# A change to a kernel

A Trainium2 kernel in Tile. Each change is traced through the code before it is run; then its result is given, and at the end why.

## The inputs

From the reference program:

~~~python
D_MODEL = 1024
BATCH = 1
SEQ = 1024
DEPTH = 2
GRID_W = 64
N_MIXERS = 2
NA_HEADS = 16
NA_HEAD_DIM = D_MODEL // NA_HEADS
NA_KH = 8
NA_KW = 16
DA_HEADS = 8
DA_HEAD_DIM = D_MODEL // (2 * DA_HEADS)
Q_BLOCK = 128
T5_BUCKETS = 32
T5_MAX_DIST = 128
D_FF = 2816
CONV_WIDTH = 3
PLE_DIM = 256
N_NORMS = 5
N_A_LAYERS = (DEPTH + 1) // 2
N_B_LAYERS = DEPTH // 2
EPS = 1e-6
kernel_name = "hybrid_natten_diffattn_convglu_encoder"
_drawn_inputs = setup_inputs
def setup_inputs(seed: int = 0) -> dict:
    key = jax.random.key(seed)
    ks = jax.random.split(key, 20)
    f32 = jnp.float32
    D, F = D_MODEL, D_FF
    nrm = lambda k, s: jax.random.normal(k, s, f32)
    return {
        'x': nrm(ks[0], (BATCH, SEQ, D)),
        'p': nrm(ks[1], (DEPTH, BATCH, SEQ, PLE_DIM)),
        'norm_g': 1.0 + 0.05 * nrm(ks[2], (DEPTH, N_NORMS, D)),
        'na_w_qkv': nrm(ks[3], (N_A_LAYERS, D, 3 * D)) * D ** -0.5,
        'na_rpb': 0.1 * nrm(ks[4], (N_A_LAYERS, NA_HEADS, 2 * NA_KH - 1, 2 * NA_KW - 1)),
        'na_w_o': nrm(ks[5], (N_A_LAYERS, D, D)) * D ** -0.5,
        'da_w_qkv': nrm(ks[6], (N_B_LAYERS, D, 3 * D)) * D ** -0.5,
        'da_lambda': 0.1 * nrm(ks[7], (N_B_LAYERS, 4, DA_HEAD_DIM)),
        'da_subln_g': 1.0 + 0.05 * nrm(ks[8], (N_B_LAYERS, 2 * DA_HEAD_DIM)),
        'da_w_o': nrm(ks[9], (N_B_LAYERS, D, D)) * D ** -0.5,
        't5_table': 0.1 * nrm(ks[10], (T5_BUCKETS, DA_HEADS)),
        'ffn_w_in': nrm(ks[11], (DEPTH, D, 2 * F)) * D ** -0.5,
        'ffn_conv_w': nrm(ks[12], (DEPTH, CONV_WIDTH, F)) * CONV_WIDTH ** -0.5,
        'ffn_conv_b': 0.02 * nrm(ks[13], (DEPTH, F)),
        'ffn_w_out': nrm(ks[14], (DEPTH, F, D)) * F ** -0.5,
        'ple_w_gate': nrm(ks[15], (DEPTH, D, D)) * D ** -0.5,
        'ple_w_proj': nrm(ks[16], (DEPTH, PLE_DIM, D)) * PLE_DIM ** -0.5,
    }
def setup_inputs(seed=0):
    import zlib
    import numpy as np
    out = dict(_drawn_inputs(seed))
    spreads = {}
    factors = {'t5_table': 3.679, 'ffn_conv_b': 3.834}
    for name, (base, spread) in spreads.items():
        noise = np.random.default_rng([zlib.crc32(name.encode()), seed]).standard_normal(out[name].shape)
        drawn = base * np.exp(spread * noise) if base else spread * noise
        out[name] = __import__('jax').numpy.asarray(drawn.astype(out[name].dtype))
    for name, factor in factors.items():
        out[name] = (out[name] * factor).astype(out[name].dtype)
    return out
~~~

## The kernel

This version passes the check below. Parts that the changes do not touch are left out, as marked.

~~~python
import math
from contextlib import ExitStack
import concourse.bass as bass
import concourse.tile as tile
from concourse import mybir
from concourse._compat import with_exitstack
F32 = mybir.dt.float32
F32R = mybir.dt.float32r
AF = mybir.ActivationFunctionType
ALU = mybir.AluOpType
PSUM = bass.MemoryType.PSUM
DRAM = bass.MemoryType.DRAM
P = 128
D = 1024
SEQ = 1024
NT = SEQ // P
KT = D // P
ROWS = 16
NB = 8
CI = 8
KEYS = 3 * P
N_HEADS = 16
D_HEADS = 8
FT = 22
PK = 2
EPS = 1e-6
LAMBDA_INIT = 0.8 - 0.6 * math.exp(-0.3)
RPITCH = 31
CW = 31 * RPITCH
RW = 1440
FW = 2 * SEQ - 1
TW = FW - P + 1
BIG = 1e30
class Trunk:
    def __init__(self, ctx, tc, ins, out, taps=None):
        self.ctx, self.tc, self.nc = ctx, tc, tc.nc
        self.i, self.out, self.taps = ins, out, taps or {}
        pool = lambda name, bufs, **k: ctx.enter_context(tc.tile_pool(name=name, bufs=bufs, reuse_waits="tile", **k))
        self.const = pool("const", 1)
        self.small = pool("small", 4)
        self.raw = pool("raw", 3)
        self.ws = pool("ws", 4)
        self.r1 = pool("r1", 4)
# ... lines 44 to 48 left out
    def uid(self, s):
        self.n += 1
        return f"{s}_{self.n}"
    def page(self, pool, tag, shape=(P, D), dt=F32, **k):
        return pool.tile(list(shape), dt, tag=tag, name=self.uid(tag), **k)
    def col(self, tag):
        return self.small.tile([P, 1], F32, tag=tag, name=self.uid(tag))
    def bank(self, pool=None):
        return (pool or self.tr).tile([P, 512], F32, tag="b1", name=self.uid("b1"))
    def scratch(self, name, shape):
        if name in self.taps:
            return self.taps[name]
        return self.dram.tile(list(shape), F32, tag=name, name=name)
    def split(self, src, hi, lo, scale=None):
        nc = self.nc
        if scale is None:
            nc.scalar.activation(hi, src, AF.Copy)
            nc.vector.tensor_tensor(out=lo, in0=src, in1=hi.bitcast(F32), op=ALU.subtract)
        else:
            nc.scalar.activation(hi, src, AF.Copy, scale=scale)
            nc.vector.scalar_tensor_tensor(
                out=lo, in0=src, scalar=scale, in1=hi.bitcast(F32), op0=ALU.mult, op1=ALU.subtract
            )
    def load_split(self, src, shape=(P, D), dst=None, scale=None):
        raw = self.page(self.raw, "raw", shape)
        self.nc.sync.dma_start(raw, src)
        if dst is None:
            hi, lo = self.page(self.ws, "ws", shape, F32R), self.page(self.ws, "ws", shape, F32R)
        else:
            hi, lo = dst
        self.split(raw, hi, lo, scale)
        return hi, lo
    def mm3(self, out, sta, mov, first, last, onto=False):
        mm = self.nc.tensor.matmul
        mm(out, sta[0], mov[0], start=first, stop=False, skip_group_check=onto)
        mm(out, sta[0], mov[1], start=False, stop=False, skip_group_check=onto)
        mm(out, sta[1], mov[0], start=False, stop=last, skip_group_check=onto)
    def rstd(self, src, junk, width, scale=1.0, tag="ss"):
        nc = self.nc
        ss = self.col(tag)
        nc.scalar.activation(junk, src, AF.Square, scale=scale, accum_out=ss)
        return self.rstd_of(ss, width)
    def rstd_of(self, ss, width):
        nc = self.nc
        nc.vector.tensor_scalar(out=ss, in0=ss, scalar1=1.0 / width, scalar2=EPS, op0=ALU.mult, op1=ALU.add)
        nc.gpsimd.tensor_tensor(out=ss, in0=ss, in1=self.mhalf, op=ALU.pow)
        return ss
    def normed(self, x, h, g=None, tag="ss"):
        r = self.rstd(x, h, D, tag=tag)
        if g is None:
            self.nc.vector.tensor_scalar_mul(h, x, r)
        else:
            self.nc.vector.scalar_tensor_tensor(out=h, in0=x, scalar=r, in1=g, op0=ALU.mult, op1=ALU.mult)
    def transposed(self, h, put, pool=None, groups=(0, 1)):
        for g in groups:
            t = self.bank(pool)
            for k in range(4):
                c = (4 * g + k) * P
                self.nc.tensor.transpose(t[:, k * P : k * P + P], h[:, c : c + P], self.ident)
            put(g, t.rearrange("p (k t) -> p k t", k=4))
    def bcast(self, pool, tag, row, **k):
        t = self.page(pool, tag, **k)
        self.nc.sync.dma_start(t, row.partition_broadcast(P))
        return t
    def rows_of(self, ap, t, blocked):
        if blocked:
            return ap.rearrange("(r c i) d -> c r i d", r=ROWS, c=NB)[t]
        return ap[t * P : t * P + P]
    def constants(self):
        nc, c = self.nc, self.const
        self.ident = c.tile([P, P], F32, tag="ident", name="ident")
        nc.sync.dma_start(self.ident, self.i["c_ident"])
        self.mhalf = c.tile([P, 1], F32, tag="mhalf", name="mhalf")
        nc.vector.memset(self.mhalf, -0.5)
    def late_constants(self):
        nc, c = self.nc, self.const
        self.convw = c.tile([P, 2, 4, FT], F32, tag="convw", name="convw")
        nc.sync.dma_start(self.convw, self.i["conv"])
        self.g4 = c.tile([P, 2, KT], F32, tag="g4", name="g4")
        nc.sync.dma_start(self.g4, self.i["g4"])
        self.subg = c.tile([P, 1], F32, tag="subg", name="subg")
        nc.sync.dma_start(self.subg, self.i["subln"])
        nc.vector.tensor_scalar_mul(self.subg, self.subg, 1.0 - LAMBDA_INIT)
    def lam(self):
        nc, c = self.nc, self.const
        lam = self.page(self.raw, "raw", (P, 4, 64))
        nc.sync.dma_start(lam, self.i["da_lambda"].rearrange("a b -> (a b)").partition_broadcast(P).rearrange("p (a b) -> p a b", a=4))
        e = []
        for k in range(2):
            s = c.tile([P, 1], F32, tag=f"lams{k}", name=f"lams{k}")
# ... lines 139 to 145 left out
        self.neglam = c.tile([P, 1], F32, tag="neglam", name="neglam")
# ... lines 147 to 149 left out
    def hT_pages(self, pool, tag):
        hi = [self.page(pool, tag, (P, 4, SEQ), F32R) for _ in range(2)]
        lo = [self.page(pool, tag, (P, 4, SEQ), F32R) for _ in range(2)]
        return hi, lo
    def put_hT(self, hT, t, unblock=False):
        def put(g, ps):
            hi, lo = hT[0][g], hT[1][g]
            if unblock:
                v = lambda a: a.rearrange("p k (r c i) -> p k r c i", r=ROWS, c=NB)[:, :, :, t, :]
                self.split(ps.rearrange("p k (r i) -> p k r i", r=ROWS), v(hi), v(lo))
            else:
                self.split(ps, hi[:, :, t * P : t * P + P], lo[:, :, t * P : t * P + P])
        return put
    def hT_of(self, hT, kt, sl):
        return hT[0][kt // 4][:, kt % 4, sl], hT[1][kt // 4][:, kt % 4, sl]
    def proj(self, w, hT, dst, tb, a=0, b=512):
        for kt in range(KT):
            self.mm3(
                dst[:, a:b], (w[0][:, kt, :], w[1][:, kt, :]), self.hT_of(hT, kt, slice(tb * 512 + a, tb * 512 + b)),
                kt == 0, kt == KT - 1,
            )
            yield
    def project(self, w, hT, dst, tb, a=0, b=512):
        for _ in self.proj(w, hT, dst, tb, a, b):
            pass
    def wblock(self, src):
        return self.load_split(src, (P, KT, P))
    def first_weights(self, layer):
        W = self.i["qkv"][layer]
        return self.wblock(W[KT]), self.wblock(W[0]), []
    def qkv_stream(self, layer, hT, x, first, mid):
        nc = self.nc
        W = self.i["qkv"][layer]
# ... lines 183 to 185 left out
        for j in range(KT):
            A = self.page(self.r2, "r2", (P, 4, SEQ), F32R)
            B = self.page(self.r2, "r2", (P, 4, SEQ), F32R)
            Q, KH, KL = [A[:, 0], A[:, 1]], [A[:, 2], A[:, 3]], [B[:, 0], B[:, 1]]
# ... lines 190 to 234 left out
            if layer == 0:
                v = B[:, 2:4].rearrange("p a (t m w) -> p (a t) m w", t=4, m=2)
                def put(g, t):
                    o, t = v[:, 4 * g : 4 * g + 4], t.rearrange("p k (m w) -> p k m w", m=2)
                    self.split(t, o[:, :, :, 0:64], o[:, :, :, 64:128])
            else:
                v = self.page(x, "v", (P, KT, P))
                def put(g, t):
                    nc.scalar.activation(v[:, 4 * g : 4 * g + 4], t, AF.Copy)
            vT = self.page(self.raw, "raw")
# ... lines 245 to 255 left out
            if j + 1 < KT:
                wq = self.wblock(W[j + 1])
            def values(j=j, v=v, vT=vT, put=put):
                self.transposed(vT, put, groups=(1,))
                self.v[2 * j + 1] = v
# ... lines 261 to 263 left out
        yield from self.first_out(layer)
    def begin(self, stream):
        self.stream, self.qk, self.v, self.credit = stream, {}, {}, 0.0
    def tick(self, part):
        self.credit += part * 48 / 8
        while self.credit >= 1:
            self.credit -= 1
            if self.stream is not None:
                self.stream = None if next(self.stream, self) is self else self.stream
    def need(self, made, j):
        while j not in made:
            self.tick(8 / 48)
    def drain(self):
        while self.stream is not None:
            self.tick(8 / 48)
    def na_bias(self, x, h):
        nc = self.nc
        R = self.skew[h % 2]
# ... lines 282 to 284 left out
        S = self.page(x, "shift", (P, 16, RPITCH), bufs=1)
        o = 15 * RPITCH + 7
        nc.sync.dma_start(S.rearrange("p a b -> p (a b)")[:, 0 : CW - o], R[:, o:CW])
        B = self.page(x, "bias", (P, 896))
# ... lines 289 to 293 left out
    def softmax_pre(self, s, bias, e):
        nc = self.nc
        mn = self.col("mn")
        nc.vector.tensor_tensor_reduce(
            out=e, in0=s, in1=bias, scale=1.0, scalar=3e38, op0=ALU.add, op1=ALU.min, accum_out=mn
        )
        sm = self.col("sum")
        nc.scalar.activation(e, e, AF.Exp, bias=mn, scale=-1.0, accum_out=sm)
        return sm
    def na_scores(self, x, n):
# ... lines 304 to 306 left out
        Q, KH, KL = self.qk[j]
        if g == 0:
            self.bias = self.na_bias(x, 2 * j + m)
        E = self.page(x, "E", (P, 2, KEYS))
        first = []
        for u in range(2):
# ... lines 313 to 317 left out
            s = self.ps.tile([P, 512], F32, tag="s", name=self.uid("s"))
# ... lines 319 to 331 left out
    def na_turn(self, x, n, g):
        E, first, blocks = self.chunk[n][:3]
        if g == 0:
            self.chunk[n] += tuple(self.page(x, a, (P, 6 * P), F32R, bufs=3) for a in ("Ahi", "Alo"))
        hi, lo = self.chunk[n][3:]
        t = self.bank()
        part = blocks[4 * g : 4 * g + 4]
        for i, (kb, u) in enumerate(part):
            ka = (kb - first[u]) * P
            self.nc.tensor.transpose(t[:, i * P : i * P + P], E[:, u, ka : ka + P], self.ident)
        w = slice(4 * g * P, (4 * g + len(part)) * P)
        self.split(t[:, : len(part) * P], hi[:, w], lo[:, w])
    def na_values(self, x, n, oT):
        nc = self.nc
        j, m, g = n // 8, n // 4 % 2, n % 4
        V = self.v[2 * j]
        _, _, blocks, hi, lo = self.chunk.pop(n)
        if g % 2 == 0:
            self.o = self.av.tile([P, 512], F32, tag="av", name=self.uid("av"))
        o = self.o
        steps = [(2 * g, 0, 2, 0), (2 * g + 1, 0, 2, 2)] + [(kb, u, 1, 4 + i) for i, (kb, u) in enumerate(blocks[4:])]
        for i, (kb, u, w, at) in enumerate(steps):
# ... lines 354 to 369 left out
    def na(self, hT, oT, first, mid):
        nc = self.nc
        N = 4 * N_HEADS
        with self.tc.tile_pool(name="xa0", bufs=2, reuse_waits="tile") as x, \
# ... lines 374 to 379 left out
            for k in range(2):
                R = self.dram.tile([P, RW], F32, tag=f"skew{k}", name=f"skew{k}")
# ... lines 382 to 405 left out
    def da_tables(self):
# ... lines 407 to 409 left out
        tab = self.const.tile([32, D_HEADS], F32, tag="t5", name="t5")
# ... lines 411 to 417 left out
        F = self.dram.tile([D_HEADS, FW], F32, tag="t5f", name="t5f")
        nc.sync.dma_start(F, f)
        W = FW + P
        self.skewed = []
        for h in range(D_HEADS):
            R = self.dram.tile([P, W], F32, tag=f"t5s{h}", name=f"t5s{h}")
# ... lines 424 to 426 left out
    def da_scores(self, x, n, m):
# ... lines 428 to 430 left out
        Q, KH, KL = self.qk[h]
# ... lines 432 to 434 left out
        s = self.ps.tile([P, 1024], F32, tag="s", name=self.uid("s"))
        q = Q[m][:, t * P : t * P + P]
        for half in range(2):
# ... lines 438 to 446 left out
        w, r0 = self.chunk[n]
# ... lines 448 to 452 left out
    def da_turn(self, x, n, g):
        nc = self.nc
        w, r0 = self.chunk[n][:2]
# ... lines 456 to 463 left out
        if g == 0:
            nc.scalar.activation(wT[:, 0:4], t, AF.Copy)
        else:
            nc.vector.tensor_copy(wT[:, 4:8], t)
    def da_values(self, x, n):
        nc = self.nc
        V = self.v[2 * (n // NT)]
        _, r0, wT = self.chunk[n]
        b = self.bank()
        o = b[:, :P]
        for k in range(KT):
            nc.tensor.matmul(o, wT[:, k], V[:, k], start=k == 0, stop=k == KT - 1)
        os = self.page(x, "os", (P, P))
        r = self.rstd(o, os, P, scale=r0)
        nc.vector.tensor_scalar(out=os, in0=o, scalar1=r0, scalar2=r, op0=ALU.mult, op1=ALU.mult)
        self.chunk[n] = b, os
    def da_out(self, x, n, oT):
        nc = self.nc
        h, t = n // NT, n % NT
        b, os = self.chunk.pop(n)
        tr = b[:, P : 2 * P]
        nc.tensor.transpose(tr, os, self.ident)
        cols = slice(t * P, t * P + P)
        if h == D_HEADS - 1:
            if t == 0:
                self.opage = self.page(self.raw, "raw")
            nc.scalar.activation(self.opage[:, cols], tr, AF.Copy, scale=self.subg)
        else:
            ot = self.page(x, "ot", (P, P))
            nc.scalar.activation(ot, tr, AF.Copy, scale=self.subg)
            nc.sync.dma_start(oT[h][:, cols], ot)
    def da(self, hT, oT, first, mid):
        N = NT * D_HEADS
        with self.tc.tile_pool(name="xa1", bufs=2, reuse_waits="tile") as x, \
# ... lines 498 to 524 left out
    def psum(self, name, bufs):
        return self.tc.tile_pool(name=self.uid("ps" + name), bufs=bufs, space=PSUM, reuse_waits="tile")
    def resident(self, pool, tag, src, scale=None, beside=None, at=KT):
        hi = [self.page(pool, tag, (P, 4, D), F32R) for _ in range(2)]
        lo = [self.page(pool, tag, (P, 4, D), F32R) for _ in range(2)]
        for kt in range(KT):
            if kt == at:
                beside()
            self.load_split(src[kt * P : kt * P + P], dst=(hi[kt // 4][:, kt % 4], lo[kt // 4][:, kt % 4]),
                            scale=None if scale is None else scale[:, kt : kt + 1])
        return [(hi[kt // 4][:, kt % 4], lo[kt // 4][:, kt % 4]) for kt in range(KT)]
    def times(self, out, sta, mov, first=True):
        for _ in self.times_steps(out, sta, mov, first):
            pass
    def times_steps(self, out, sta, mov, first=True, last=True):
        mm = self.nc.tensor.matmul
        n = len(sta)
        for k, ((sh, sl), (wh, wl)) in enumerate(zip(sta, mov)):
            for z, (a, b) in enumerate(((sh, wh), (sh, wl), (sl, wh))):
                for half in range(len(out)):
                    w = slice(half * 512, half * 512 + 512)
                    mm(out[half], a, b[:, w], start=first and k + z == 0, stop=last and k == n - 1 and z == 2)
                if z == 0:
                    yield
            yield
    def out_part(self, layer, t):
        raw = self.page(self.raw, "raw", (P, KT - 1, P))
        self.nc.sync.dma_start(raw, self.oT[layer][: KT - 1, :, t * P : t * P + P].rearrange("j p t -> p j t"))
        hi, lo = self.page(self.ws, "ws", (P, KT, P), F32R), self.page(self.ws, "ws", (P, KT, P), F32R)
        self.split(raw, hi[:, : KT - 1], lo[:, : KT - 1])
        return hi, lo
    def first_out(self, layer):
        src = self.i[("na_w_o", "da_w_o")[layer]]
        parts = []
        self.W = self.resident(self.r1, "r1", src, None, lambda: parts.extend(self.out_part(layer, 0)), (5, 7)[layer])
        hi, lo = parts
        m = [self.bank(self.pj), self.bank(self.pj)]
        yield
        yield from self.times_steps(m, [(hi[:, k], lo[:, k]) for k in range(KT - 1)], self.W[: KT - 1], last=False)
        self.out0 = hi, lo, m
    def mix_out(self, layer, x_in, x1, begin):
        nc = self.nc
        sub = ALU.subtract
        X = {k: self.page(self.r2, "r2", (P, 2, 4, 512), F32R) for k in ("B11", "T2", "B21", "T1")}
        with self.tc.tile_pool(name=f"xb{layer}", bufs=2, reuse_waits="tile") as x, self.psum("m", 2) as pm:
            g1 = self.bcast(x, "g1", self.i["norm_g"][layer, 1], bufs=1)
            g2 = self.bcast(x, "g2", self.i["norm_g"][layer, 2], bufs=1)
            b12, b21, b22 = (self.page(x, k, (P, 4, 512), bufs=1) for k in ("B12", "B21", "B22"))
            W, last = self.W, self.opage
            def load(t):
                hi, lo = self.out0[:2] if t == 0 else self.out_part(layer, t)
                self.split(last[:, t * P : t * P + P], hi[:, KT - 1], lo[:, KT - 1])
                xi = self.page(x, "x")
                nc.sync.dma_start(xi, self.rows_of(x_in, t, layer == 0))
                return hi, lo, xi
            def of(a, t):
                if layer == 0:
                    return a.rearrange("p k (r c i) -> p k r c i", r=ROWS, c=NB // 2)[:, :, :, t % 4, :]
                return a[:, :, t % 4 * P : t % 4 * P + P]
            def both(k, t):
                hi, lo = X[k][:, 0], X[k][:, 1]
                return of(hi, t), of(lo, t)
            tt = nc.vector.tensor_tensor
            def put(t):
                def of_group(g, ps):
                    if layer == 0:
                        ps = ps.rearrange("p k (r i) -> p k r i", r=ROWS)
                    if t < 4:
                        hi, lo = both(("B11", "B21")[g], t)
                        nc.scalar.activation(hi, ps, AF.Copy)
                        tt(out=lo, in0=ps, in1=hi.bitcast(F32), op=sub)
                        if g == 1:
                            nc.scalar.activation(of(b21, t), ps, AF.Copy)
                    elif g == 0:
                        hi, lo = both("B11", t)
                        tt(out=of(b12, t), in0=ps, in1=hi.bitcast(F32), op=sub)
                        tt(out=of(b12, t), in0=of(b12, t), in1=lo.bitcast(F32), op=sub)
                        self.split(of(b12, t), *both("T1", t))
                    else:
                        nc.scalar.activation(of(b22, t), ps, AF.Copy)
                        tt(out=of(b12, t), in0=of(b22, t), in1=of(b12, t), op=sub)
                        self.split(of(b12, t), *both("T2", t))
                        on = nc.gpsimd.tensor_tensor
                        on(out=of(b21, t), in0=of(b21, t), in1=of(b12, t), op=sub)
                        for a in both("B11", t):
                            on(out=of(b12, t), in0=of(b12, t), in1=a.bitcast(F32), op=sub)
                return of_group
            ready = [load(0), load(1)]
            hs = []
            for t in range(NT):
                hi, lo, xi = ready.pop(0)
                part = [(hi[:, k], lo[:, k]) for k in range(KT)]
                h = self.page(x, "h")
                if t == 0:
                    m = self.out0[2]
                    self.times(m, part[KT - 1 :], W[KT - 1 :], first=False)
                else:
                    m = pm.tile([P, D], F32, tag="m", name=self.uid("m"))
                    m = [m[:, :512], m[:, 512:]]
                    self.times(m, part, W)
                ss = [self.col("ss"), self.col("sy")]
                for half in range(2):
                    nc.scalar.activation(h[:, half * 512 : half * 512 + 512], m[half], AF.Square, accum_out=ss[half])
                nc.vector.tensor_tensor(out=ss[0], in0=ss[0], in1=ss[1], op=ALU.add)
                r = self.rstd_of(ss[0], D)
                for half in range(2):
                    w = slice(half * 512, half * 512 + 512)
                    nc.vector.scalar_tensor_tensor(
                        out=h[:, w], in0=m[half], scalar=r, in1=g1[:, w], op0=ALU.mult, op1=ALU.mult
                    )
                nc.vector.tensor_tensor(out=xi, in0=h, in1=xi, op=ALU.add)
                nc.sync.dma_start(self.rows_of(x1, t, layer == 0), xi)
                self.normed(xi, h, g2)
                hs.append(h)
                if t + 2 < NT:
                    ready.append(load(t + 2))
                if t > 0:
                    self.transposed(hs[t - 1], put(t - 1))
            begin(layer, X)
            self.transposed(hs[-1], put(NT - 1))
            for k, a in (("T3", b12), ("B22", b22), ("T4", b21)):
                X[k] = self.page(self.r1, "r1", (P, 2, 4, 512), F32R)
                self.split(a, X[k][:, 0], X[k][:, 1])
        return X
    def weights_of(self, layer, f):
        raw = []
        for b in (f, FT + f):
            w = self.page(self.raw, "raw", (P, KT, P))
            self.nc.sync.dma_start(w, self.i["w_in"][layer][b])
            raw += [w[:, :4], w[:, 4:]]
        return dict(zip(("A11", "A12", "A21", "A22"), raw))
    def operand(self, src, pool=None):
        o = self.page(self.ws, "ws", (P, 2, 4, P), F32R) if pool is None else self.page(pool, "wa", (P, 2, 4, P), F32R, bufs=5)
        self.split(src, o[:, 0], o[:, 1])
        return o
    def product(self, ps, o, X, first):
        for k in range(4):
            self.mm3(ps, (o[:, 0, k], o[:, 1, k]), (X[:, 0, k], X[:, 1, k]), first and k == 0, k == 3, not first)
    def gate_begun(self, layer, X):
        A = [self.weights_of(layer, 0), None]
        o = [[self.operand(A[0]["A11"]), self.operand(A[0]["A12"])]]
        A[1] = self.weights_of(layer, 1)
        o.append([self.operand(A[1]["A11"]), self.operand(A[1]["A12"])])
        self.begun = []
        self.spare = self.page(self.r1, "r1", (P, 8, 512))
        for f in range(2):
            ps, p1 = self.bank(self.pj), self.spare[:, 4 + f]
            self.product(ps, o[f][0], X["B11"], True)
            self.nc.scalar.activation(p1, ps, AF.Copy)
            self.begun.append((A[f], ps, p1))
        for f in range(2):
            self.product(self.begun[f][1], o[f][1], X["B21"], False)
    def gated(self, layer, X, spill):
        nc = self.nc
        sub, add = ALU.subtract, ALU.add
        cw = lambda k, f: self.convw[:, layer, k, f : f + 1]
        S, Z = self.spare[:, :4].rearrange("p s (k n) -> p s k n", k=4), self.spare[:, 4:]
        def halves(c):
            if layer == 0:
                v = c.rearrange("p (r h j) -> p h r j", r=ROWS, h=2)
                return [v[:, n] for n in range(2)]
            return [c[:, :512], c[:, 512:]]
        def wide(a):
            return a.rearrange("p (r j) -> p r j", r=ROWS) if layer == 0 else a
        def taps(c, g, n, f):
            def tap(out, src, k):
                nc.vector.scalar_tensor_tensor(out=out, in0=src, scalar=cw(k, f), in1=out, op0=ALU.mult, op1=add)
            if layer == 1:
                if n == 0:
# ... lines 694 to 698 left out
                return
            rows = lambda a, k: a.rearrange("p (r j) -> p r j", j=k)
            if n == 0:
                tap(rows(c, 64)[:, :, 1:33], rows(g, 32), 0)
                tap(rows(c, 64)[:, 0, 0:31], rows(g, 32)[:, 0, 1:32], 2)
                tap(rows(c[:, 63:1023], 64)[:, :, 0:32], rows(g, 32)[:, 1:], 2)
            else:
                tap(rows(c[:, 33:993], 64)[:, :, 0:32], rows(g, 32)[:, :15], 0)
                tap(rows(c, 64)[:, 15, 33:64], rows(g, 32)[:, 15, 0:31], 0)
                tap(rows(c, 64)[:, :, 31:63], rows(g, 32), 2)
        with self.tc.tile_pool(name=f"xd{layer}", bufs=1, reuse_waits="tile") as y, \
             self.psum("c", 2) as pc:
            for f in range(FT):
                A, pa, p1 = self.begun[f] if f < 2 else (self.weights_of(layer, f), None, None)
                if pa is None:
                    o1 = self.operand(A["A11"])
                tt = nc.gpsimd.tensor_tensor
                tt(out=S[:, 0], in0=A["A21"], in1=A["A22"], op=add)
                tt(out=S[:, 1], in0=S[:, 0], in1=A["A11"], op=sub)
                tt(out=S[:, 2], in0=A["A11"], in1=A["A21"], op=sub)
                tt(out=S[:, 3], in0=A["A12"], in1=S[:, 1], op=sub)
                wa = lambda src: self.operand(src, y)
                s2 = wa(S[:, 1])
                if pa is None:
                    o2 = self.operand(A["A12"])
                s1, s3, s4, a22 = wa(S[:, 0]), self.operand(S[:, 2]), wa(S[:, 3]), wa(A["A22"])
                pcf = self.bank(pc)
                if pa is None:
                    pa, p1 = self.bank(self.pj), self.page(y, "p1", (P, 512), bufs=2)
                    self.product(pa, o1, X["B11"], True)
                    nc.scalar.activation(p1, pa, AF.Copy)
                    self.product(pcf, s2, X["T2"], True)
# ... lines 731 to 764 left out
                nc.sync.dma_start(spill["A12"][p], c[:, t1])
                nc.sync.dma_start(spill["A22"][p], c[:, t2])
                tt(out=Z[:, 0], in0=even[:, t2], in1=c[:, t2], op=add)
                tt(out=Z[:, 1], in0=Z[:, 0], in1=even[:, t1], op=sub)
                tt(out=Z[:, 2], in0=even[:, t1], in1=even[:, t2], op=sub)
                tt(out=Z[:, 3], in0=c[:, t1], in1=Z[:, 1], op=sub)
                for n, k in enumerate(("S1", "S2", "S3", "S4")):
                    nc.sync.dma_start(spill[k][p], Z[:, n])
    def mixed(self, layer, f_acc, spill, ps):
        nc = self.nc
        sub, add = ALU.subtract, ALU.add
        NP = FT // 2
        w = self.i["ffn_w_out"][layer].rearrange("(n k p) d -> p n k d", k=2, p=P)
        pages = [self.page(self.r2, "r2", (P, 2, 4, 512)) for _ in range(4)]
        rings = [self.page(self.r1, "r1", (P, 2, 2, 2, 512), F32R) for _ in range(2)]
        pages += [self.page(self.r1, "r1", (P, 2, 4, 512)) for _ in range(2)]
        loaded = set()
        self.turns = 0
        def quadrant(n, q):
            c = min(2, NP - 2 * n)
            if (n, q) not in loaded:
                loaded.add((n, q))
                src = w[:, 2 * n : 2 * n + c, q // 2, q % 2 * 512 : q % 2 * 512 + 512]
                nc.sync.dma_start(pages[n][:, :c, q], src)
            return pages[n][:, :c, q]
        def product(ps, key, mov, first):
            for n in range((NP + 1) // 2):
                c = min(2, NP - 2 * n)
                at = self.turns % 2
                self.turns += 1
                raw = self.page(self.raw, "raw", (P, 2, 512))
                nc.sync.dma_start(raw[:, :c], spill[key][2 * n : 2 * n + c].rearrange("n p t -> p n t"))
                sta, b = rings[0][:, at], rings[1][:, at]
                self.split(raw[:, :c], sta[:, 0, :c], sta[:, 1, :c])
                self.split(mov(n), b[:, 0, :c], b[:, 1, :c])
                for i in range(c):
                    for t in range(4):
                        s = slice(t * P, t * P + P)
                        self.mm3(ps[t], (sta[:, 0, i, s], sta[:, 1, i, s]), (b[:, 0, i], b[:, 1, i]),
                                 first and n + i == 0, 2 * n + i == NP - 1, not first)
                    yield
        def over(n, q, a, b):
            out = quadrant(n, q)
            nc.vector.tensor_tensor(out=out, in0=quadrant(n, a), in1=quadrant(n, b), op=sub)
            return out
        def whole(*a):
            for _ in product(*a):
                pass
        one, two = [self.bank(ps) for _ in range(4)], [self.bank(k) for k in (self.pj, self.pj, self.tr, self.tr)]
        c11, c12 = [f_acc[t][:, :512] for t in range(4)], [f_acc[t][:, 512:] for t in range(4)]
        c21, c22 = [f_acc[t][:, :512] for t in range(4, 8)], [f_acc[t][:, 512:] for t in range(4, 8)]
        whole(one, "A11", lambda n: quadrant(n, 0), True)
        for t in range(4):
            nc.scalar.activation(c21[t], one[t], AF.Copy)
        whole(one, "A12", lambda n: quadrant(n, 2), False)
        for t in range(4):
            nc.scalar.activation(c11[t], one[t], AF.Copy)
        whole(two, "S1", lambda n: over(n, 0, 1, 0), True)
        for t in range(4):
            nc.scalar.activation(c22[t], two[t], AF.Copy)
        whole(two, "S4", lambda n: quadrant(n, 3), False)
        for t in range(4):
            nc.vector.tensor_tensor(out=c12[t], in0=two[t], in1=c21[t], op=add)
            nc.gpsimd.tensor_tensor(out=c22[t], in0=c22[t], in1=c21[t], op=add)
        one = [self.bank(ps) for _ in range(4)]
        whole(one, "S2", lambda n: over(n, 0, 3, 0), True)
        for t in range(4):
            nc.vector.tensor_tensor(out=c12[t], in0=one[t], in1=c12[t], op=add)
        whole(one, "S3", lambda n: over(n, 1, 3, 1), False)
        for t in range(4):
            nc.vector.tensor_tensor(out=c22[t], in0=one[t], in1=c22[t], op=add)
        yield
        yield from product(one, "A22", lambda n: over(n, 2, 2, 0), False)
        for t in range(4):
            nc.vector.tensor_tensor(out=c21[t], in0=one[t], in1=c21[t], op=add)
    def embed(self, layer, f_acc, x, x1, x3, product):
        nc = self.nc
        last = layer == 1
        next(product)
        hT = None if last else self.hT_pages(self.r1, "r1")
        g3 = self.bcast(x, "g3", self.i["norm_g"][layer, 3])
        g0 = None if last else self.bcast(x, "g0", self.i["norm_g"][layer + 1, 0])
        rows = [slice(t * P, t * P + P) for t in range(NT)]
        h, part, e = [None] * NT, [None] * NT, [None] * NT
        def residual(t):
            f = f_acc[t]
            xi = self.page(self.raw, "raw")
            nc.sync.dma_start(xi, x1[rows[t]])
            h[t] = self.page(x, "h", bufs=2)
            r = self.rstd(f, h[t], D)
            nc.vector.scalar_tensor_tensor(out=f, in0=f, scalar=r, in1=g3, op0=ALU.mult, op1=ALU.mult)
            nc.vector.tensor_tensor(out=f, in0=f, in1=xi, op=ALU.add)
            self.normed(f, h[t])
        def turn(t):
            hi, lo = part[t] = [self.page(self.ws, "ws", (P, KT, P), F32R) for _ in range(2)]
            self.transposed(h[t], lambda g, ps: self.split(ps, hi[:, 4 * g : 4 * g + 4], lo[:, 4 * g : 4 * g + 4]))
        def gate(t, o):
            f = f_acc[t]
            e[t] = self.page(self.raw, "raw")
            nc.sync.dma_start(e[t], self.pp[layer][rows[t]])
            for w in (slice(0, 512), slice(512, D)) if last and t == NT - 1 else (slice(0, D),):
                nc.scalar.activation(o[:, w], o[:, w], AF.Sigmoid)
                nc.vector.tensor_tensor(out=e[t][:, w], in0=e[t][:, w], in1=o[:, w], op=ALU.mult)
                nc.vector.tensor_tensor(out=f[:, w], in0=f[:, w], in1=e[t][:, w], op=ALU.add)
                nc.sync.dma_start(x3[rows[t]][:, w], f[:, w])
            if not last:
                self.normed(f, e[t], g0, tag="sx")
        def to_next(t, groups=(0, 1)):
            self.transposed(e[t], self.put_hT(hT, t), self.pj if t < NT - 2 else None, groups)
        def mid(k):
            if k >= KT - 2:
                to_next(NT - 1, (k - KT + 2,))
        residual(0)
        residual(1)
        for n, _ in enumerate(product):
            if n == 3:
                turn(0)
        W = self.resident(self.r2, "r2", self.i["ple_w_gate"][layer], self.g4[:, layer])
        yield
        with self.psum("g", 2) as pg:
            for t in range(NT):
                if t + 1 < NT:
                    turn(t + 1)
                o = pg.tile([P, D], F32, tag="g", name=self.uid("g"))
                hi, lo = part[t]
                sta = [(hi[:, k], lo[:, k]) for k in range(KT)]
                if last and t == NT - 1:
                    for half in (slice(0, 512), slice(512, D)):
                        self.times((o[:, half],), sta, [(a[:, half], b[:, half]) for a, b in W])
                else:
                    self.times((o[:, :512], o[:, 512:]), sta, W)
                gate(t, o)
                if t + 2 < NT:
                    residual(t + 2)
                if t > 0 and not last:
                    to_next(t - 1)
        yield hT, mid
# ... lines 902 to 921 left out
    def enter(self, hT):
        nc = self.nc
        hs = [self.page(self.r2, "r2", (P, 4, D)) for _ in range(2)]
        with self.tc.tile_pool(name="xe", bufs=1, reuse_waits="tile") as x:
            turn = lambda u, groups=(0, 1): self.transposed(hs[u // 4][:, u % 4], self.put_hT(hT, u), groups=groups)
            begun = []
            def begin(w):
                ps = self.bank(self.pj)
                self.project(w, hT, ps, 0, 0, 256)
                begun.append((ps, 256))
            for t in range(NT):
                xi = self.page(x, "x", bufs=NT)
                nc.sync.dma_start(xi, self.rows_of(self.i["x"], t, True))
                if t == 0:
                    g0 = self.bcast(x, "g0", self.i["norm_g"][0, 0])
                h = hs[t // 4][:, t % 4]
                self.normed(xi, h, g0)
                if t == 1:
                    wk, wq, _ = self.first_weights(0)
                if t == 3:
                    turn(0), turn(1), begin(wk), turn(2), begin(wq), turn(3)
            first = wk, wq, begun
        def mid(k):
            turn(4 + k // 2, (k % 2,))
        return first, mid
    def run(self):
# ... lines 948 to 956 left out
        first, mid = self.enter(hT)
        self.late_constants()
        for n in range(2):
# ... lines 960 to 962 left out
            X = self.mix_out(n, x_in[n], x1[n], self.gate_begun)
            self.gated(n, X, spill)
            with self.tc.tile_pool(name=f"xc{n}", bufs=1, reuse_waits="tile") as x, \
                 self.tc.tile_pool(name=f"xe{n}", bufs=1, reuse_waits="tile") as y:
                f_acc = [x.tile([P, D], F32, tag=f"f{t}", name=self.uid("facc")) for t in range(NT)]
# ... lines 968 to 972 left out
def trunk_kernel(ctx, tc, ins, out, taps=None):
    trunk = Trunk(ctx, tc, ins, out, taps)
    with tc.manual_schedule(engines={mybir.EngineType.PE}):
        trunk.run()
def lay_out(x, p, norm_g, na_w_qkv, na_rpb, na_w_o, da_w_qkv, da_lambda, da_subln_g, da_w_o, t5_table,
            ffn_w_in, ffn_conv_w, ffn_conv_b, ffn_w_out, ple_w_gate, ple_w_proj):
    import numpy as np
    def blocks(w):
        L, K, N = w.shape
        return w.reshape(L, K // P, P, N // P, P).transpose(0, 3, 2, 1, 4)
    r, ci = np.arange(ROWS)[:, None, None, None], np.arange(CI)[None, :, None, None]
    rk, kc = np.arange(ROWS)[None, None, :, None], np.arange(3 * CI)[None, None, None, :]
    r0 = np.clip(r - 4, 0, ROWS - 8)
# ... lines 986 to 1014 left out
def kernel(**inputs):
    import numpy as np
    import concourse.bacc as bacc
    from concourse.bass_utils import run_bass_kernel_spmd
    arrays = {f"in_{n}": np.ascontiguousarray(a) for n, a in lay_out(**{n: np.asarray(a) for n, a in inputs.items()}).items()}
    nc = bacc.Bacc("TRN2", target_bir_lowering=False, num_devices=1)
    ins = {n[3:]: nc.dram_tensor(n, a.shape, mybir.dt.from_np(a.dtype), kind="ExternalInput").ap() for n, a in arrays.items()}
    out = nc.dram_tensor("out_0", (1, SEQ, D), F32, kind="ExternalOutput").ap()
    with tile.TileContext(nc, schedule_with_timeline_sim=True) as tc:
        trunk_kernel(tc, ins, out[0])
    r = run_bass_kernel_spmd(nc, [arrays], core_ids=[0])
    return r.results[0]["out_0"]
~~~

## The check

Each version is built for the chip and then run in the instruction-level simulator with its race detector on. The run must end, and the outputs must be finite and agree with the reference within bounds. A version can fail by a data race, a semaphore race, a deadlock, NaN or inf, wrong values, a read of memory that it has not written, or a refusal by the build. The simulator fills memory that was never written with NaN and refuses most reads of bytes that still belong to an earlier tile. Tile gives a tile its slot at its first write; tiles of one tag take their slots in the order in which the code first writes them, while other ready work may be reordered; a deadlock over slots is found when the kernel is built. The race detector takes semaphore waits and drains, with what follows from them, as order. Queue order serves between TensorE's matmuls and transposes, except in the row-tile case below; on another engine it does not order a compute instruction's write after an earlier compute instruction's read, whatever the distance. It also counts as data races, when nothing orders them, two engines on one PSUM bank and 32-partition quadrant, reads included; two matmuls from different row tiles of one tiling mode into one bank and quadrant; and two Pool instructions in which different Q7 cores both read or both write the same 16 partitions, the cores being counted from each operand's start partition. A wait on an engine's compute instruction covers its earlier compute instructions. Most reads of SBUF or PSUM bytes last written under another tensor's name are refused, padding included.

## Change 1, to the kernel above

~~~diff
--- before.py
+++ after.py
@@ -83,18 +83,13 @@
         mm(out, sta[0], mov[0], start=first, stop=False, skip_group_check=onto)
         mm(out, sta[0], mov[1], start=False, stop=False, skip_group_check=onto)
         mm(out, sta[1], mov[0], start=False, stop=last, skip_group_check=onto)
-    def rstd(self, src, junk, width, scale=1.0, tag="ss"):
-        nc = self.nc
+    def rstd(self, src, junk, tag="ss"):
         ss = self.col(tag)
-        nc.scalar.activation(junk, src, AF.Square, scale=scale, accum_out=ss)
-        return self.rstd_of(ss, width)
-    def rstd_of(self, ss, width):
-        nc = self.nc
-        nc.vector.tensor_scalar(out=ss, in0=ss, scalar1=1.0 / width, scalar2=EPS, op0=ALU.mult, op1=ALU.add)
-        nc.gpsimd.tensor_tensor(out=ss, in0=ss, in1=self.mhalf, op=ALU.pow)
+        self.nc.scalar.activation(junk, src, AF.Square, scale=D**-0.5, accum_out=ss)
+        self.nc.gpsimd.tensor_scalar(out=ss, in0=ss, scalar1=EPS, scalar2=-0.5, op0=ALU.add, op1=ALU.pow)
         return ss
     def normed(self, x, h, g=None, tag="ss"):
-        r = self.rstd(x, h, D, tag=tag)
+        r = self.rstd(x, h, tag)
         if g is None:
             self.nc.vector.tensor_scalar_mul(h, x, r)
         else:
@@ -118,8 +113,6 @@
         nc, c = self.nc, self.const
         self.ident = c.tile([P, P], F32, tag="ident", name="ident")
         nc.sync.dma_start(self.ident, self.i["c_ident"])
-        self.mhalf = c.tile([P, 1], F32, tag="mhalf", name="mhalf")
-        nc.vector.memset(self.mhalf, -0.5)
     def late_constants(self):
         nc, c = self.nc, self.const
         self.convw = c.tile([P, 2, 4, FT], F32, tag="convw", name="convw")
@@ -474,7 +467,10 @@
         for k in range(KT):
             nc.tensor.matmul(o, wT[:, k], V[:, k], start=k == 0, stop=k == KT - 1)
         os = self.page(x, "os", (P, P))
-        r = self.rstd(o, os, P, scale=r0)
+        r = self.col("ss")
+        nc.scalar.activation(os, o, AF.Square, scale=r0, accum_out=r)
+        nc.vector.tensor_scalar(out=r, in0=r, scalar1=1.0 / P, scalar2=EPS, op0=ALU.mult, op1=ALU.add)
+        nc.gpsimd.tensor_single_scalar(out=r, in_=r, scalar=-0.5, op=ALU.pow)
         nc.vector.tensor_scalar(out=os, in0=o, scalar1=r0, scalar2=r, op0=ALU.mult, op1=ALU.mult)
         self.chunk[n] = b, os
     def da_out(self, x, n, oT):
@@ -567,14 +563,16 @@
         sub = ALU.subtract
         X = {k: self.page(self.r2, "r2", (P, 2, 4, 512), F32R) for k in ("B11", "T2", "B21", "T1")}
         with self.tc.tile_pool(name=f"xb{layer}", bufs=2, reuse_waits="tile") as x, self.psum("m", 2) as pm:
+            W, last = self.W, self.opage
+            order = (0, 4, 1, 5, 2, 3, 6, 7)
+            ready = [self.page(x, "x"), self.page(x, "x")]
             g1 = self.bcast(x, "g1", self.i["norm_g"][layer, 1], bufs=1)
             g2 = self.bcast(x, "g2", self.i["norm_g"][layer, 2], bufs=1)
+            hs = [self.page(x, "h"), self.page(x, "h")]
             b12, b21, b22 = (self.page(x, k, (P, 4, 512), bufs=1) for k in ("B12", "B21", "B22"))
-            W, last = self.W, self.opage
-            def load(t):
+            def load(t, xi):
                 hi, lo = self.out0[:2] if t == 0 else self.out_part(layer, t)
                 self.split(last[:, t * P : t * P + P], hi[:, KT - 1], lo[:, KT - 1])
-                xi = self.page(x, "x")
                 nc.sync.dma_start(xi, self.rows_of(x_in, t, layer == 0))
                 return hi, lo, xi
             def of(a, t):
@@ -609,12 +607,13 @@
                         for a in both("B11", t):
                             on(out=of(b12, t), in0=of(b12, t), in1=a.bitcast(F32), op=sub)
                 return of_group
-            ready = [load(0), load(1)]
-            hs = []
-            for t in range(NT):
+            ready = [load(t, ready[n]) for n, t in enumerate(order[:2])]
+            for n, t in enumerate(order):
                 hi, lo, xi = ready.pop(0)
                 part = [(hi[:, k], lo[:, k]) for k in range(KT)]
-                h = self.page(x, "h")
+                h = hs[n] if n < 2 else self.page(x, "h")
+                if n >= 2:
+                    hs.append(h)
                 if t == 0:
                     m = self.out0[2]
                     self.times(m, part[KT - 1 :], W[KT - 1 :], first=False)
@@ -624,9 +623,11 @@
                     self.times(m, part, W)
                 ss = [self.col("ss"), self.col("sy")]
                 for half in range(2):
-                    nc.scalar.activation(h[:, half * 512 : half * 512 + 512], m[half], AF.Square, accum_out=ss[half])
-                nc.vector.tensor_tensor(out=ss[0], in0=ss[0], in1=ss[1], op=ALU.add)
-                r = self.rstd_of(ss[0], D)
+                    w = slice(half * 512, half * 512 + 512)
+                    nc.scalar.activation(h[:, w], m[half], AF.Square, scale=D**-0.5, accum_out=ss[half])
+                r = ss[0]
+                nc.vector.tensor_scalar(out=r, in0=r, scalar1=ss[1], scalar2=EPS, op0=ALU.add, op1=ALU.add)
+                nc.gpsimd.tensor_single_scalar(out=r, in_=r, scalar=-0.5, op=ALU.pow)
                 for half in range(2):
                     w = slice(half * 512, half * 512 + 512)
                     nc.vector.scalar_tensor_tensor(
@@ -635,16 +636,26 @@
                 nc.vector.tensor_tensor(out=xi, in0=h, in1=xi, op=ALU.add)
                 nc.sync.dma_start(self.rows_of(x1, t, layer == 0), xi)
                 self.normed(xi, h, g2)
-                hs.append(h)
-                if t + 2 < NT:
-                    ready.append(load(t + 2))
-                if t > 0:
-                    self.transposed(hs[t - 1], put(t - 1))
-            begin(layer, X)
+                if n + 2 < NT:
+                    ready.append(load(order[n + 2], self.page(x, "x")))
+                if n > 0:
+                    self.transposed(hs[n - 1], put(order[n - 1]))
+                if n == NT - 2:
+                    begin = begin(layer, X)
+                    next(begin)
+            next(begin)
             self.transposed(hs[-1], put(NT - 1))
-            for k, a in (("T3", b12), ("B22", b22), ("T4", b21)):
+            late = (("T3", b12), ("B22", b22), ("T4", b21))
+            def first_three(a):
+                if layer == 0:
+                    return a.rearrange("p k (r c i) -> p k r c i", r=ROWS, c=NB // 2)[:, :, :, :3, :].rearrange(
+                        "p k r c i -> p k r (c i)")
+                return a[:, :, : 3 * P]
+            for k, a in late:
                 X[k] = self.page(self.r1, "r1", (P, 2, 4, 512), F32R)
-                self.split(a, X[k][:, 0], X[k][:, 1])
+                self.split(first_three(a), first_three(X[k][:, 0]), first_three(X[k][:, 1]))
+            for k, a in late:
+                self.split(of(a, NT - 1), *both(k, NT - 1))
         return X
     def weights_of(self, layer, f):
         raw = []
@@ -661,9 +672,10 @@
         for k in range(4):
             self.mm3(ps, (o[:, 0, k], o[:, 1, k]), (X[:, 0, k], X[:, 1, k]), first and k == 0, k == 3, not first)
     def gate_begun(self, layer, X):
-        A = [self.weights_of(layer, 0), None]
+        A = [self.weights_of(layer, 0)]
         o = [[self.operand(A[0]["A11"]), self.operand(A[0]["A12"])]]
-        A[1] = self.weights_of(layer, 1)
+        yield
+        A.append(self.weights_of(layer, 1))
         o.append([self.operand(A[1]["A11"]), self.operand(A[1]["A12"])])
         self.begun = []
         self.spare = self.page(self.r1, "r1", (P, 8, 512))
@@ -674,6 +686,7 @@
             self.begun.append((A[f], ps, p1))
         for f in range(2):
             self.product(self.begun[f][1], o[f][1], X["B21"], False)
+        yield
     def gated(self, layer, X, spill):
         nc = self.nc
         sub, add = ALU.subtract, ALU.add
@@ -712,7 +725,7 @@
                 A, pa, p1 = self.begun[f] if f < 2 else (self.weights_of(layer, f), None, None)
                 if pa is None:
                     o1 = self.operand(A["A11"])
-                tt = nc.gpsimd.tensor_tensor
+                tt = (nc.gpsimd if f else nc.vector).tensor_tensor
                 tt(out=S[:, 0], in0=A["A21"], in1=A["A22"], op=add)
                 tt(out=S[:, 1], in0=S[:, 0], in1=A["A11"], op=sub)
                 tt(out=S[:, 2], in0=A["A11"], in1=A["A21"], op=sub)
@@ -776,8 +789,9 @@
         NP = FT // 2
         w = self.i["ffn_w_out"][layer].rearrange("(n k p) d -> p n k d", k=2, p=P)
         pages = [self.page(self.r2, "r2", (P, 2, 4, 512)) for _ in range(4)]
-        rings = [self.page(self.r1, "r1", (P, 2, 2, 2, 512), F32R) for _ in range(2)]
-        pages += [self.page(self.r1, "r1", (P, 2, 4, 512)) for _ in range(2)]
+        rings = [self.page(self.r1, "r1", (P, 4, 2, 512), F32R) for _ in range(2)]
+        pages.append(self.page(self.r1, "r1", (P, 2, 4, 512)))
+        pages.append(self.spare[:, :4].rearrange("p (c q) w -> p c q w", c=1))
         loaded = set()
         self.turns = 0
         def quadrant(n, q):
@@ -790,23 +804,26 @@
         def product(ps, key, mov, first):
             for n in range((NP + 1) // 2):
                 c = min(2, NP - 2 * n)
-                at = self.turns % 2
-                self.turns += 1
                 raw = self.page(self.raw, "raw", (P, 2, 512))
                 nc.sync.dma_start(raw[:, :c], spill[key][2 * n : 2 * n + c].rearrange("n p t -> p n t"))
-                sta, b = rings[0][:, at], rings[1][:, at]
-                self.split(raw[:, :c], sta[:, 0, :c], sta[:, 1, :c])
-                self.split(mov(n), b[:, 0, :c], b[:, 1, :c])
+                b = mov(n)
                 for i in range(c):
+                    at = self.turns % 4
+                    self.turns += 1
+                    (sh, sl), (bh, bl) = ((r[:, at, 0], r[:, at, 1]) for r in rings)
+                    self.split(raw[:, i], sh, sl)
+                    self.split(b[:, i], bh, bl)
                     for t in range(4):
                         s = slice(t * P, t * P + P)
-                        self.mm3(ps[t], (sta[:, 0, i, s], sta[:, 1, i, s]), (b[:, 0, i], b[:, 1, i]),
-                                 first and n + i == 0, 2 * n + i == NP - 1, not first)
-                    yield
+                        self.mm3(ps[t], (sh[:, s], sl[:, s]), (bh, bl), first and n + i == 0, 2 * n + i == NP - 1, not first)
+                yield
         def over(n, q, a, b):
             out = quadrant(n, q)
             nc.vector.tensor_tensor(out=out, in0=quadrant(n, a), in1=quadrant(n, b), op=sub)
             return out
+        def beside(n, *a):
+            over(n, *a)
+            return n
         def whole(*a):
             for _ in product(*a):
                 pass
@@ -827,14 +844,14 @@
             nc.vector.tensor_tensor(out=c12[t], in0=two[t], in1=c21[t], op=add)
             nc.gpsimd.tensor_tensor(out=c22[t], in0=c22[t], in1=c21[t], op=add)
         one = [self.bank(ps) for _ in range(4)]
-        whole(one, "S2", lambda n: over(n, 0, 3, 0), True)
+        whole(one, "S2", lambda n: over(beside(n, 1, 3, 1), 0, 3, 0), True)
         for t in range(4):
             nc.vector.tensor_tensor(out=c12[t], in0=one[t], in1=c12[t], op=add)
-        whole(one, "S3", lambda n: over(n, 1, 3, 1), False)
+        yield
+        whole(one, "S3", lambda n: quadrant(beside(n, 2, 2, 0), 1), False)
         for t in range(4):
             nc.vector.tensor_tensor(out=c22[t], in0=one[t], in1=c22[t], op=add)
-        yield
-        yield from product(one, "A22", lambda n: over(n, 2, 2, 0), False)
+        yield from product(one, "A22", lambda n: quadrant(n, 2), False)
         for t in range(4):
             nc.vector.tensor_tensor(out=c21[t], in0=one[t], in1=c21[t], op=add)
     def embed(self, layer, f_acc, x, x1, x3, product):
@@ -851,7 +868,7 @@
             xi = self.page(self.raw, "raw")
             nc.sync.dma_start(xi, x1[rows[t]])
             h[t] = self.page(x, "h", bufs=2)
-            r = self.rstd(f, h[t], D)
+            r = self.rstd(f, h[t])
             nc.vector.scalar_tensor_tensor(out=f, in0=f, scalar=r, in1=g3, op0=ALU.mult, op1=ALU.mult)
             nc.vector.tensor_tensor(out=f, in0=f, in1=xi, op=ALU.add)
             self.normed(f, h[t])
@@ -877,13 +894,13 @@
         residual(0)
         residual(1)
         for n, _ in enumerate(product):
-            if n == 3:
-                turn(0)
+            if n in (2, 4):
+                turn(n // 2 - 1)
         W = self.resident(self.r2, "r2", self.i["ple_w_gate"][layer], self.g4[:, layer])
         yield
         with self.psum("g", 2) as pg:
             for t in range(NT):
-                if t + 1 < NT:
+                if 1 < t + 1 < NT:
                     turn(t + 1)
                 o = pg.tile([P, D], F32, tag="g", name=self.uid("g"))
                 hi, lo = part[t]
~~~

### Trace

1. The hunks, in order.
 - `rstd` loses `width`/`scale`: Square with `scale=D**-0.5`, then one Pool `tensor_scalar` (add, pow). `rstd_of` and `mhalf` go. `normed` passes `tag` by position.
 - `da_values` gets its own column `r` (tag `ss`), with a Pool `tensor_single_scalar`.
 - `mix_out`: `order = (0,4,1,5,2,3,6,7)`; `x` and `h` tiles made early; `begin` becomes a generator; late splits are cut into positions 0 to 2 and 3.
 - `gate_begun` yields twice.
 - `gated`: `tt` is Vector when f is 0.
 - `mixed`: rings become `(P,4,2,512)`, the sixth page is `self.spare[:, :4]`, `yield` moves, `beside` runs a subtraction early, the first outer yield precedes S3.
 - `embed`: `turn` at n 2 and 4; `turn(1)` skipped in the gate loop.

2. Is the new norm arithmetic equal? Old: sum/1024 + EPS, power -0.5. New: sum of (x/32)², because D**-0.5 is 1/32, then EPS, then the power. These agree. In `mix_out`, `scalar1=ss[1], scalar2=EPS` with two adds gives ss0+ss1+EPS, both halves already scaled. `da_values` keeps 1/P on Vector. Operands are [P,1] fp32 in SBUF, so Pool does not touch PSUM; o in PSUM is read by ScalarE and Vector only. The Trainium skill does not say whether Pool's scalar form takes `pow`; the old code used `pow` on Pool in the tensor form. This leaves a small residue of builder risk. Printed callers of `rstd` are `normed` and `residual`, both with the new arguments; unseen callers are not guessed at.

3. Does the permuted order feed `put` correctly? `put(t)` for t >= 4 reads B11 at position t%4, and b21 too. Transposes run one trip behind: n=1 put(0), n=2 put(4), n=3 put(1), n=4 put(5), n=5 put(2), n=6 put(3), n=7 put(6), then put(7). Position 0 is written by put(0) before put(4), 1 before 5, 2 before 6, 3 before 7. Closed. `out0` serves t=0, which is still first, and its pj banks are used at n=0.

4. Do `h` and `x` slots (two each) cycle? `hs` starts with two tiles; n=0 uses `hs[0]`, n=1 `hs[1]`, n=2 appends index 2. At n=2 the write of the third `h` needs `hs[0]` finished; its transpose stood at n=1. At the last trip `hs[7]` is `hs[-1]`, and `hs[6]` was transposed at n=7. The `x` tile for `load(order[n+2], ...)` comes after the DMA and `normed` of trip n. Each `h` is filled by Square before use; both cycle without a knot.

5. Does the early `next(begin)` starve `raw` (3) or `ws` (4)? At n=5 `load(7)` is the last reader of `self.opage`, so at n=6 `raw` has no long holder. `weights_of(0)` takes two pages; the first is freed by the A11/A12 operands. The second call takes the third slot, then the freed one. `ws` at n=6 holds load(6) and load(7); operands for f=0 take load(6)'s pair, whose matmuls stand earlier at n=6. Operands for f=1 take load(7)'s pair, freed by the matmuls of n=7, earlier on PE than the products. No cycle.

6. Are B11 and B21 complete when products run? The second `next(begin)` follows n=7; put(3) ran at n=6, so positions 0 to 3 exist. The generator stops at its final `yield`, and all of `self.begun` is filled. `spare` (16 KiB) is first written there in an `r1` slot left by `W`, whose last matmul is n=7; T3, B22 and T4 follow in the other three.

7. Does the cut in the late splits cover everything? Layer 0: `first_three` gives [P,4,16,24]; c has step 8 and i count 8, so (c i) merges with step 1. Position 3 is `of(a,7)` with i 8 columns. 24+8 = 32 per row, all of it. Layer 1: 384+128 = 512. Three free dims, as `of` already has. The position-3 splits come after put(7), and for b21 after its Pool subtraction. All bytes are written before `gated`.

8. `gated` at f=0 on Vector: all operands are fp32 SBUF from partition 0, so the quadrant hazard that the Trainium skill's VectorE page describes is absent. f=1 on Pool overwrites `S`, whose readers at f=0 are other engines' instructions on the same tile, which Tile tracks. Part of this loop is left out.

9. Does `pages[5]` over `spare` collide? NP=11, so n=5 has c = 1, and the view is [P,1,4,512]. `r1` then holds two rings (each 4·2·512·4 = 16 KiB), one page and `spare`: four slots. `S` occupies the same `spare` bytes, last read by `gated`'s operands; the DMA goes into the same tile name after those reads, as a tracked write. `Z` and its spill DMAs use `spare[:, 4:]`, disjoint. hT's four `r1` tiles are first written at `to_next`, after the product is exhausted.

10. Ring turns: each of 11 k-steps takes at = 0,1,2,3,0...; the slice is rewritten after matmuls four steps back, a PE to ScalarE/Vector dependence inside one tile. Start holds only for n=i=0 when first; stop at 2n+i=10. Both match the old flags.

11. Does `beside` change values? After S1, q0 = B12-B11. During S2: q1 = B22-B12 first, then q0 = B22-q0. Neither reads the other's new value. During S3: q2 = B21-q0, with the final q0; q2's previous use (A12) is over. A22 takes q2. The values equal the old ones.

12. Does the earlier first yield expose an unfinished `f_acc`? `residual(0)` and `residual(1)` use f_acc[0] and [1]: c11 is set after A12, c12 after S2, both before the yield. S3 and A22 add to c22 and c21, rows 4 to 7, only. Final.

13. Does `turn` still cover every t? A22 yields once per n, six times, n=0..5: n=2 gives turn(0), n=4 gives turn(1). S3 runs before the first of those yields. In the gate loop t=0 skips, t=1 does turn(2), t=6 does turn(7). `ws` then holds four tiles; `resident` passes `dst` and takes none; turn(2) reuses part[0], whose matmuls are at t=0. The `yield` between returns to left-out lines of `run`; whether they need `ws` there is not visible. The `tr` banks of `two` were released after S4, and `h`'s third tile waits on turn(0), already placed.

14. Weighed up: no printed fault survives. The riskiest new access is `pages[5]` over `self.spare[:, :4]`, closed by the single tile name, c = 1 at n=5, and all readers of `S` standing before. Remaining doubt is Pool's scalar `pow` form and the unseen caller at `embed`'s yield. The forecast is that the check is met.

Verdict before the run: it passes the check (chance of passing: 82 in 100).

### Result

The version was refused by the build.

~~~text
AssertionError: tensor_scalar on nc.gpsimd: op0=add and op1=pow must each be one of bypass, add, subtract, mult, max, min, is_equal, is_gt, is_ge, is_le, is_lt, the Pool engine's TENSOR_SCALAR op set (neuron-cc: NCC_IXCG966 "Instruction engine check failed (Pool)"; a bit-vector op pair is a Vector-engine-only form there, NCC_IBIR766). not_equal and the bit-vector ops run on nc.vector.tensor_scalar; divide, pow, mod and abs_max on neither engine's tensor_scalar
  line 974, in run: first, mid = self.enter(hT)
  line 955, in enter: self.normed(xi, h, g0)
  line 92, in normed: r = self.rstd(x, h, tag)
  line 89, in rstd: self.nc.gpsimd.tensor_scalar(out=ss, in0=ss, scalar1=EPS, scalar2=-0.5, op0=ALU.add, op1=ALU.pow)
~~~

## Trying a fix

Step 2 left this as builder risk and step 14 kept it as doubt. The message refuses `op0=add` with `op1=pow` on `nc.gpsimd.tensor_scalar`: Pool's scalar form takes only eleven listed ops, and `pow` is on neither engine's scalar list. It fires in `rstd`, called by `normed` from `enter`, the first norm traced. The change replaced a Pool `tensor_tensor` power by this form and removed `self.mhalf`. The two Pool `tensor_single_scalar` powers, in `da_values` and `mix_out`, are the same slip. A repair can supply the exponent as a [P, 1] tensor for the accepted tensor form, at all three places. Moving the power to Vector's scalar form would not serve, by the message's last words. The new Square scale and the EPS addition can stay.

~~~diff
--- before.py
+++ after.py
@@ -87,5 +87,6 @@
         ss = self.col(tag)
         self.nc.scalar.activation(junk, src, AF.Square, scale=D**-0.5, accum_out=ss)
-        self.nc.gpsimd.tensor_scalar(out=ss, in0=ss, scalar1=EPS, scalar2=-0.5, op0=ALU.add, op1=ALU.pow)
+        self.nc.gpsimd.tensor_scalar(out=ss, in0=ss, scalar1=EPS, scalar2=0.0, op0=ALU.add, op1=ALU.add)
+        self.nc.gpsimd.tensor_tensor(out=ss, in0=ss, in1=self.mhalf, op=ALU.pow)
         return ss
     def normed(self, x, h, g=None, tag="ss"):
@@ -114,4 +115,6 @@
         self.ident = c.tile([P, P], F32, tag="ident", name="ident")
         nc.sync.dma_start(self.ident, self.i["c_ident"])
+        self.mhalf = c.tile([P, 1], F32, tag="mhalf", name="mhalf")
+        nc.vector.memset(self.mhalf, -0.5)
     def late_constants(self):
         nc, c = self.nc, self.const
@@ -471,5 +474,5 @@
         nc.scalar.activation(os, o, AF.Square, scale=r0, accum_out=r)
         nc.vector.tensor_scalar(out=r, in0=r, scalar1=1.0 / P, scalar2=EPS, op0=ALU.mult, op1=ALU.add)
-        nc.gpsimd.tensor_single_scalar(out=r, in_=r, scalar=-0.5, op=ALU.pow)
+        nc.gpsimd.tensor_tensor(out=r, in0=r, in1=self.mhalf, op=ALU.pow)
         nc.vector.tensor_scalar(out=os, in0=o, scalar1=r0, scalar2=r, op0=ALU.mult, op1=ALU.mult)
         self.chunk[n] = b, os
@@ -628,5 +631,5 @@
                 r = ss[0]
                 nc.vector.tensor_scalar(out=r, in0=r, scalar1=ss[1], scalar2=EPS, op0=ALU.add, op1=ALU.add)
-                nc.gpsimd.tensor_single_scalar(out=r, in_=r, scalar=-0.5, op=ALU.pow)
+                nc.gpsimd.tensor_tensor(out=r, in0=r, in1=self.mhalf, op=ALU.pow)
                 for half in range(2):
                     w = slice(half * 512, half * 512 + 512)
~~~

All three powers return to the tensor form that the passing kernel used, and the remaining Pool scalar instruction uses two adds, both on the message's list. `mhalf` takes the same constant space as before. Tile orders the Pool write and read of `ss`. The build stopped in `enter`, so the slot order of `mix_out`, the shared `spare` page and the moved yields are still untried; they carry most of the remaining risk. Chance of passing: 77 in 100.

The patched version passed the check.

The run confirms that the three powers build in tensor form and that the patched version meets the check; it was not run on a chip. The patch cures the fault. It gives up the single Pool instruction of `rstd`, which becomes an addition and a power, and the removal of `self.mhalf`. That the powers in `da_values` and `mix_out` "are the same slip" is likely only: the build stopped earlier, and no run tested those hunks alone.

## Why change 1 failed

The deciding rule is the build's own: Pool's scalar form has a fixed op set, and the acceptance of an op in the tensor form on the same engine does not bring it into that set. Before the change the lines were protected by their form: `nc.gpsimd.tensor_tensor(out=ss, in0=ss, in1=self.mhalf, op=ALU.pow)` read its exponent from a tile, and the scalar instruction before it held only a multiplication and an addition.

On a chip. The build refuses this version, so no program exists and nothing reaches a chip.

The trace in hindsight. Step 2 went wrong. It checked the arithmetic and the memory spaces, saw that the scalar and tensor forms might not share an op set, and then counted the open question as "a small residue of builder risk". The printed code gave a warning: the passing kernel kept a whole [P, 1] constant, `self.mhalf`, filled by `nc.vector.memset(self.mhalf, -0.5)`, only to feed a tensor-tensor power, while it used scalar immediates freely elsewhere, as in `rstd_of`. Removing `mhalf` was therefore a risky edit, yet step 14 named `pages[5]` over `self.spare[:, :4]` as the riskiest new access and kept the scalar `pow` only as a remaining doubt.

Step 7 says "Three free dims, as `of` already has", which holds for layer 0 only; in layer 1 `first_three` gives two free dims, `[P,4,384]`. The coverage it computes is still right.

Step 5 says that the first page of `weights_of(0)` is freed by the A11/A12 operands. That is false: `gated` reads `A["A11"]` and `A["A12"]` again at f=0 to form `S`, so the page is released only there, and the fourth `raw` page waits for it. That page holds A21 and A22 of f=1, which are first read at f=1 in `gated`, so the conclusion of no cycle stands; the patched version keeps these lines and passed.

To carry over. When a change moves an ALU op such as `pow` from a `tensor_tensor` with a constant tile to a `tensor_scalar` immediate, check that the scalar instruction on that engine takes the op; the tensor form's acceptance is no evidence.
